# A change to a kernel

A Trainium2 kernel in Tile. Each change is traced through the code before it is run; then its result is given, and at the end why.

## The inputs

From the reference program:

~~~python
D_MODEL = 1024
BATCH = 1
SEQ = 256
DEPTH = 4
N_MIXERS = 4
N_HEADS = 8
HEAD_DIM = D_MODEL // N_HEADS
D_FF = 4 * D_MODEL
ROPE_THETA = 10000.0
NORM_EPS = 1e-6
NEG_INF = -1e30
NSA_KV_GROUPS = 2
NSA_HEADS_PER_GROUP = N_HEADS // NSA_KV_GROUPS
NSA_CMP_BLOCK = 32
NSA_CMP_STRIDE = 16
NSA_SEL_BLOCK = 64
NSA_SEL_TOPK = 16
NSA_WINDOW = 512
NSA_QBLOCK = 64
NSA_FORCE_BONUS = 1000.0
NSA_IN_DIM = N_HEADS * HEAD_DIM + 6 * NSA_KV_GROUPS * HEAD_DIM + 3 * N_HEADS
SB_QBLOCK = 128
CONV_WIDTH = 31
MOBA_BLOCK = 256
MOBA_TOPK = 3
MOBA_QBLOCK = 32
N_NSA = (DEPTH + 3) // 4
N_SB = (DEPTH + 2) // 4
N_CONV = (DEPTH + 1) // 4
N_MOBA = DEPTH // 4
kernel_name = 'hybrid_nsa_stickbreak_conformer_moba_trunk'
_drawn_inputs = setup_inputs
def setup_inputs(seed: int = 0) -> dict:
    key = jax.random.key(seed)
    keys = iter(jax.random.split(key, 32))
    def w(shape, fan_in):
        return jax.random.normal(next(keys), shape, jnp.float32) * (fan_in ** -0.5)
    def gain(shape):
        return 1.0 + 0.05 * jax.random.normal(next(keys), shape, jnp.float32)
    def small(shape, s):
        return s * jax.random.normal(next(keys), shape, jnp.float32)
    D, DH, L = D_MODEL, HEAD_DIM, NSA_CMP_BLOCK
    return {
        'x': jax.random.normal(next(keys), (BATCH, SEQ, D), jnp.float32),
        'attn_norm': gain((DEPTH, D)),
        'mlp_norm': gain((DEPTH, D)),
        'mlp_w_up': w((DEPTH, D, D_FF), D),
        'mlp_w_down': w((DEPTH, D_FF, D), D_FF),
        'nsa_w_in': w((N_NSA, D, NSA_IN_DIM), D),
        'nsa_q_norm': gain((N_NSA, DH)),
        'nsa_k_norm': gain((N_NSA, 3, DH)),
        'nsa_cmp_pos': small((N_NSA, 2, L, DH), 0.1),
        'nsa_w_cmp': w((N_NSA, 2, L, DH, DH), L * DH),
        'nsa_w_out': w((N_NSA, N_HEADS * DH, D), N_HEADS * DH),
        'sb_w_in': w((N_SB, D, 3 * N_HEADS * DH), D),
        'sb_w_out': w((N_SB, N_HEADS * DH, D), N_HEADS * DH),
        'conv_w_in': w((N_CONV, D, 2 * D), D),
        'conv_dw_w': w((N_CONV, CONV_WIDTH, D), CONV_WIDTH),
        'conv_dw_b': small((N_CONV, D), 0.02),
        'conv_ln_g': gain((N_CONV, D)),
        'conv_ln_b': small((N_CONV, D), 0.02),
        'conv_w_out': w((N_CONV, D, D), D),
        'moba_w_in': w((N_MOBA, D, 3 * N_HEADS * DH), D),
        'moba_q_norm': gain((N_MOBA, DH)),
        'moba_k_norm': gain((N_MOBA, DH)),
        'moba_w_out': w((N_MOBA, N_HEADS * DH, D), N_HEADS * DH),
    }
def setup_inputs(seed=0):
    import zlib
    import numpy as np
    out = dict(_drawn_inputs(seed))
    spreads = {}
    factors = {'nsa_q_norm': 3.948,
     'nsa_k_norm': 4.259,
     'conv_dw_b': 4.145,
     'conv_ln_g': 3.298,
     'conv_ln_b': 8.0,
     'moba_q_norm': 8.0,
     'moba_k_norm': 8.0}
    for name, (base, spread) in spreads.items():
        noise = np.random.default_rng([zlib.crc32(name.encode()), seed]).standard_normal(out[name].shape)
        drawn = base * np.exp(spread * noise) if base else spread * noise
        out[name] = __import__('jax').numpy.asarray(drawn.astype(out[name].dtype))
    for name, factor in factors.items():
        out[name] = (out[name] * factor).astype(out[name].dtype)
    return out
~~~

## The kernel

This version passes the check below. Parts that the changes do not touch are left out, as marked.

~~~python
import math
from contextlib import ExitStack
import numpy as np
import concourse.bass as bass
import concourse.tile as tile
from concourse import mybir
from concourse._compat import with_exitstack
F32 = mybir.dt.float32
F32R = mybir.dt.float32r
AF = mybir.ActivationFunctionType
ALU = mybir.AluOpType
AX = mybir.AxisListType
P = 128
S = 256
D = 1024
NT = S // P
KT = D // P
DFF = 4096
NH = 8
DH = 128
EPS = 1e-6
SCALE = DH ** -0.5
NEG = -1e30
CW = 31
NEG_SUM = -1e20
HU = 144
CONV_PLAN = (
# ... lines 28 to 30 left out
    (("stack", 3),),
    (("stack", 4), ("fetch", 0)),
    (("stack", 5), ("fetch", 1), ("pe", 0), ("taps", 4)),
    (("stack", 6), ("fetch", 2), ("pe", 1), ("taps", 5), ("pe", 2), ("taps", 6), ("split", 0)),
    (("stack", 7), ("fetch", 3), ("rows", 0), ("rows", 1), ("pe", 3), ("taps", 7), ("pe", 4), ("rows", 2), ("rows", 3),
     ("pe", 5), ("split", 1), ("pe", 6), ("rows", 4), ("rows", 5), ("pe", 7), ("rows", 6), ("rows", 7)),
)
FILL = 11
EARLY = 2
LATE = 8
STEPS = ((0, 1), (1, 1), (2, 2), (4, 2), (6, 2))
TURNS = (6,)
UNITS = ((4, 0), (4, 1)) + tuple((h, t) for t in range(2) for h in range(5, 8))
M1 = 3
LAG = 1
UPF = 2
FIRST = 4
NSA_CHUNKS = (
# ... lines 49 to 55 left out
NSA_BASE = {"q": 0, "kc": 1024, "vc": 1280, "ks": 1536, "vs": 1792, "kw": 2048, "vw": 2304, "gates": 2560}
class Norm:
    pass
@with_exitstack
def trunk(ctx: ExitStack, tc: tile.TileContext, A: dict, out: bass.AP):
    nc = tc.nc
    const = ctx.enter_context(tc.tile_pool(name="const", bufs=1))
    rawp = ctx.enter_context(tc.tile_pool(name="rawp", bufs=3))
    hlp = ctx.enter_context(tc.tile_pool(name="hlp", bufs=8))
    act = ctx.enter_context(tc.tile_pool(name="act", bufs=2))
    sm = ctx.enter_context(tc.tile_pool(name="sm", bufs=4))
    ps = ctx.enter_context(tc.tile_pool(name="ps", bufs=2, space=bass.MemoryType.PSUM))
    def bank(tag, name):
        return ps.tile([P, 512], F32, tag=tag, bufs=4 if tag == "B" else 2, name=name)
    def start_norm(i):
        n = Norm()
        n.g = gains[:, i]
        n.xT = act.tile([P, KT, 2, NT, P], F32R, tag="aT", name="xT")
        n.s2 = act.tile([P, S], F32, tag="s2", name="s2")
        return n
    def split(hi, lo, src):
        a = nc.scalar.copy(hi, src)
        return a, nc.vector.tensor_sub(lo, src, hi.bitcast(F32))
    def prep(n, m):
        gain_split(n, m)
        squares(n, m)
    def gain_split(n, m):
        hi = n.xT[:, m, 0].rearrange("p t c -> p (t c)")
        lo = n.xT[:, m, 1].rearrange("p t c -> p (t c)")
        nc.scalar.mul(hi, xr[:, m], n.g[:, m:m + 1])
        nc.vector.scalar_tensor_tensor(lo, xr[:, m], n.g[:, m:m + 1], hi.bitcast(F32), op0=ALU.mult, op1=ALU.subtract)
    def squares(n, m):
        if m == 0:
            nc.scalar.activation(n.s2, xr[:, m], AF.Square)
        else:
            sq = act.tile([P, S], F32, tag="sq", name="sq")
            nc.scalar.activation(sq, xr[:, m], AF.Square)
            nc.vector.tensor_add(n.s2, n.s2, sq)
    def token_stats(n, tag):
        o = bank(tag, "ms")
        for t in range(NT):
            nc.tensor.matmul(o[:, 2 * t:2 * t + 2], lhsT=n.s2[:, t * P:(t + 1) * P], rhs=mean[:, 0:2], start=t == 0,
                             stop=t == NT - 1, skip_group_check=True)
        n.me = sm.tile([P, NT], F32, tag="nme", name="nme")
        nc.vector.tensor_scalar(n.me, o[:, 0:2 * NT].rearrange("p (t c) -> p t c", c=2)[:, :, 0], EPS, None,
                                op0=ALU.add)
    def finish(m, o, n):
        nc.vector.tensor_add(xr[:, m], xr[:, m], o)
        prep(n, m)
    def rstd(n):
        r = sm.tile([P, NT], F32, tag="rstd", name="rstd")
        nc.gpsimd.tensor_tensor(r, n.me, nhalf[:, :NT], op=ALU.pow)
        return [r[:, t:t + 1] for t in range(NT)]
    def broadcast_rows(dst, cols, tag):
        o = bank(tag, "bc")
        for t in range(NT):
            nc.tensor.matmul(o[:, t * P:(t + 1) * P], lhsT=cols[t].to_broadcast([P, P]), rhs=ident, start=t == 0,
                             stop=t == NT - 1, skip_group_check=True)
        if dst is None:
            return o
        nc.scalar.copy(dst, o[:, :S])
    def piece(src, n, parts, before=None, raw=None):
        w = n // parts
        loaded = raw is not None
        if not loaded:
            raw = rawp.tile([P, 2048], F32, tag="raw", name="raw")
        if before is None and not loaded:
            nc.sync.dma_start(raw[:, :n], src)
        got = []
        for i in range(parts):
            wh = hlp.tile([P, 1024], F32R, tag="wh", name="wh")
            wl = hlp.tile([P, 1024], F32R, tag="wl", name="wl")
            r = raw[:, i * w:(i + 1) * w]
            if before is None:
                nc.scalar.copy(wh[:, :w], r)
                nc.vector.tensor_sub(wl[:, :w], r, wh[:, :w].bitcast(F32))
            else:
                for k in range(2):
                    h = slice(k * w // 2, (k + 1) * w // 2)
                    go = before()
                    nc.sync.dma_start(r[:, h], src[:, i * w + h.start:i * w + h.stop])
                    go()
                    nc.scalar.copy(wh[:, h], r[:, h])
                    nc.vector.tensor_sub(wl[:, h], r[:, h], wh[:, h].bitcast(F32))
            got.append((wh, wl))
        return got
    def col_chunk(w, off, width, before=None, halves=(0, 1), raw=None):
        views = []
        for half in halves:
            n = 4 * width
            for wh, wl in piece(w[:, off + half * n:off + (half + 1) * n], n, 2, before, None if half else raw):
                for k in range(2):
                    views.append((wh[:, k * width:(k + 1) * width], wl[:, k * width:(k + 1) * width]))
        return views
    waiting = []
    def flush():
        while waiting:
            waiting.pop(0)()
    def mm3(o, aT, kt, t, w, first, last):
        wh, wl = w
        nc.tensor.matmul(o, lhsT=aT[:, kt, 0, t, :], rhs=wh, start=first, stop=False)
        nc.tensor.matmul(o, lhsT=aT[:, kt, 0, t, :], rhs=wl, start=False, stop=False)
        nc.tensor.matmul(o, lhsT=aT[:, kt, 1, t, :], rhs=wh, start=False, stop=last)
    def proj(aT, views, width, tags):
        os_ = [bank(tag, "proj") for tag in tags]
        for kt in range(KT):
            if kt in TURNS and waiting:
                waiting.pop(0)()
            for t in range(NT):
                mm3(os_[t][:, :width], aT, kt, t, views[kt], kt == 0, kt == KT - 1)
        return os_
    def proj_T(aT, v, fs):
        os_ = [bank("B", "projT") for f in fs]
        for kt in range(KT):
            for part, width in enumerate((2 * S, S)):
                rhs = aT[:, kt] if part == 0 else aT[:, kt, 0]
                for o, f in zip(os_, fs):
                    nc.tensor.matmul(o[:, :width], lhsT=v[kt][part][:, f * P:(f + 1) * P], rhs=rhs,
                                     start=kt == 0 and part == 0, stop=kt == KT - 1 and part == 1)
        return os_
    def mm3_T(o, w, aT, kt, first, last):
        wh, wl = w
        nc.tensor.matmul(o, lhsT=wh, rhs=aT[:, kt, 0], start=first, stop=False, skip_group_check=True)
        nc.tensor.matmul(o, lhsT=wh, rhs=aT[:, kt, 1], start=False, stop=False, skip_group_check=True)
        nc.tensor.matmul(o, lhsT=wl, rhs=aT[:, kt, 0], start=False, stop=last, skip_group_check=True)
    class Acc:
        def __init__(self):
            self.b = {}
        def add(self, m, w, aT, kt, first, last):
            if m // 2 not in self.b:
                self.b[m // 2] = bank("AC"[m // 4], f"acc{m // 2}")
            fs = slice(m * P, (m + 1) * P)
            mm3_T(self.tile(m), (w[0][:, fs], w[1][:, fs]), aT, kt, first and m % 2 == 0, last)
        def tile(self, m):
            return self.b[m // 2][:, (m % 2) * S:(m % 2 + 1) * S]
    class Out:
        def __init__(self, aT, w, n, early=4):
            self.aT, self.n = aT, n
            self.w, self.src, self.raws = [], w, {}
            self.acc = Acc()
            if early:
                self.load(range(early))
        def load(self, parts):
            for i in parts:
                self.w += piece(self.src[:, i * 2048:(i + 1) * 2048], 2048, 2, raw=self.raws.get(i))
        def fetch(self, i, eng):
            self.raws[i] = rawp.tile([P, 2048], F32, tag="raw", name="raw")
            eng.dma_start(self.raws[i], self.src[:, i * 2048:(i + 1) * 2048])
        def go(self, kts, ms):
            last = KT - 1 in kts
            pairs = [(m, kt) for m in ms for kt in kts] if last else [(m, kt) for kt in kts for m in ms]
            for m, kt in pairs:
                self.acc.add(m, self.w[kt], self.aT, kt, kt == 0, kt == KT - 1)
                if kt == KT - 1:
                    finish(m, self.acc.tile(m), self.n)
    def mlp(i, n, nxt_i, side=None, raw=None):
        with tc.tile_pool(name=f"mlp{i}", bufs=2) as mp:
# ... lines 213 to 217 left out
            rinv = sm.tile([P, NT], F32, tag="rinv", name="rinv")
            if final:
                xs = [mp.tile([P, D], F32, tag=f"xs{t}", bufs=1, name=f"xs{t}") for t in range(NT)]
            def stats():
                token_stats(n, "B")
                nc.vector.reciprocal(rinv, n.me)
                if final:
                    for t in range(NT):
                        for c in range(2):
                            pt = bank("B", "xt")
                            for k in range(4):
                                nc.tensor.transpose(pt[:, k * P:(k + 1) * P], xr[:, 4 * c + k, t * P:(t + 1) * P],
                                                    ident)
                            nc.scalar.copy(xs[t][:, c * 512:(c + 1) * 512], pt)
            def add(t, h):
                y = mp.tile([P, 512], F32, tag="y", name="y")
                moved = nc.scalar.mul(y, rows[t, h], rinv[:, t:t + 1])
                def go():
                    pt = bank("A", "yT")
                    for k in range(4):
                        nc.tensor.transpose(pt[:, k * P:(k + 1) * P], y[:, k * P:(k + 1) * P], ident)
                    x = xr[:, 4 * h:4 * h + 4, t * P:(t + 1) * P]
                    nc.vector.tensor_add(x, x, pt.rearrange("p (a b) -> p a b", b=P))
                    if t == NT - 1:
                        for k in range(4):
                            gain_split(nxt, 4 * h + k)
                waiting.append(go)
                return moved
            def up(j):
                v = col_chunk(A[f"up{i}"], j * 4096, 512, raw=None if j else raw)
                s = mp.tile([P, 4, S], F32, tag="s", name="s")
                os_ = []
                for f in range(4):
# ... lines 251 to 253 left out
                    b = mp.tile([P, S], F32, tag="b", name="b")
                    nc.scalar.copy(b, o[:, S:])
                    nc.vector.tensor_add(s[:, f], o[:, :S], b)
                q = mp.tile([P, 4, S], F32, tag="q", name="q")
                nc.vector.scalar_tensor_tensor(q, s, 0.0, s, op0=ALU.max, op1=ALU.mult)
                u = mp.tile([P, 4, 2, NT, P], F32R, tag="u", name="u")
# ... lines 260 to 300 left out
    def gain_tables(eng, G, tabs, gains, gsw, n):
        st = rawp.tile([P, 2048], F32, tag="raw", name="tabs")
        g = st[:, :2 * n * DH].rearrange("p (i n d) -> p i n d", i=2, n=n)
        for i, a in enumerate((gains, gsw)):
            nc.sync.dma_start(g[:, i], bass.AP(tensor=a.tensor, offset=a.offset, ap=[[0, P], [DH, n], [1, DH]]))
        cs = st[:, 1024:].rearrange("p (t q i d) -> p t q i d", t=NT, q=2, i=2)
        nc.sync.dma_start(cs, tabs)
        for t in range(NT):
            for i in range(2):
                eng.tensor_tensor(G[:, t, i, 0], g[:, i, 0], cs[:, t, 0, i], op=ALU.mult)
                eng.tensor_tensor(G[:, t, i, 1:], g[:, i, 1:],
                                        cs[:, t, 1, i][:, None, :].to_broadcast([P, n - 1, DH]), op=ALU.mult)
    def swapped(a, nh):
        return bass.AP(tensor=a.tensor, offset=a.offset + 64, ap=[a.ap[0], [DH, nh], [-64, 2], [1, 64]])
    def head_sum(pool, v, nh, me, ss):
        sq = pool.tile([P, 4, DH], F32, tag="t2", bufs=3, name="sq")
        nc.scalar.activation(sq[:, :nh], v, AF.Square)
        nc.vector.tensor_reduce(ss, sq[:, :nh], axis=AX.X, op=ALU.add)
        nc.vector.tensor_scalar(ss, ss, me, None, op0=ALU.add)
    def head_scale(pool, v, nh, me, dst):
        ss = sm.tile([P, 4], F32, tag="ss", name="ss")
        head_sum(pool, v, nh, me, ss[:, :nh])
        nc.gpsimd.tensor_tensor(dst, ss[:, :nh], nhalf[:, :nh], op=ALU.pow)
    def head_scales(pool, os_, nh, he, joint=True):
        ss = sm.tile([P, NT, 4], F32, tag="ss2", name="ss2")
        got = []
        for t in range(NT):
            head_sum(pool, os_[t][:, :nh * DH].rearrange("p (h d) -> p h d", d=DH), nh, he[t], ss[:, t, :nh])
            if not joint:
                r = sm.tile([P, 4], F32, tag="rs", name="rs")
                nc.gpsimd.tensor_tensor(r[:, :nh], ss[:, t, :nh], nhalf[:, :nh], op=ALU.pow)
                got.append(r)
        if joint:
            rs = sm.tile([P, NT, 4], F32, tag="rs8", name="rs8")
# ... lines 335 to 338 left out
    def rope(pool, src, nh, g1, g2, shape4=None):
        m1 = pool.tile([P, 4, DH], F32, tag="m1", bufs=M1, name="m1")
        m2 = pool.tile([P, 4, DH], F32, tag="t2", bufs=3, name="m2")
# ... lines 342 to 355 left out
    def normed(pool, src, nh, rs):
        v = src.rearrange("p (h d) -> p h d", d=DH)
        qn = pool.tile([P, 4 * DH], F32, tag="t2", bufs=3, name="qn")
        nc.vector.tensor_tensor(qn[:, :nh * DH].rearrange("p (h d) -> p h d", d=DH), v,
                                rs[:, :nh, None].to_broadcast([P, nh, DH]), op=ALU.mult)
        return qn[:, :nh * DH]
    def head_eps(n):
        got = []
        for t in range(NT):
            e = sm.tile([P, 1], F32, tag="heps", name="heps")
            nc.vector.tensor_scalar(e, n.me[:, t:t + 1], DH * EPS, None, op0=ALU.mult)
            got.append(e)
        return got
    def nsa(n, first):
        aT = n.xT
        nxt = start_norm(4)
        with tc.tile_pool(name="nsa", bufs=1) as sp:
            G = sp.tile([P, NT, 2, 4, DH], F32, name="G")
            mks = sp.tile([P, 256], F32, name="mks")
            mk = sp.tile([P, 256], F32R, name="mk")
            diag2 = mk[:, None, :P].to_broadcast([P, 2, P])
            posT = sp.tile([P, 2, 32], F32, name="posT")
            qT = sp.tile([P, NH, S], F32, name="qT")
            kcat = sp.tile([P, 2, 544], F32, name="kcat")
            vv = sp.tile([P, NT, 2, 2, DH], F32, name="vv")
            gates = sp.tile([P, NT, NH, 3], F32, name="gates")
            rq = sp.tile([P, NT, NH], F32, name="rq")
            nrq = sp.tile([P, NT, NH], F32, name="nrq")
            vcmp = sp.tile([P, DH], F32, name="vcmp")
            wcmp = [sp.tile([P, P], F32, name=f"wcmp{i}") for i in range(3)]
            quarters = sp.tile([P, 32], F32, name="quarters")
            oT = act.tile([P, KT, 2, NT, P], F32R, tag="aT", name="oT")
            with tc.tile_pool(name="nsw", bufs=2) as wp:
                he, rx, nrx = [], [], []
                def stats():
                    token_stats(n, "B")
                    he.extend(head_eps(n))
                    rx.extend(rstd(n))
                    for t in range(NT):
                        r_ = sm.tile([P, 1], F32, tag="nrx", name="nrx")
                        nc.vector.tensor_scalar(r_, rx[t], -1.0, None, op0=ALU.mult)
                        nrx.append(r_)
                def transpose_to(dsts, srcs):
                    def go():
                        pt = bank("B", "pt")
                        for i, s_ in enumerate(srcs):
                            nc.tensor.transpose(pt[:, i * P:(i + 1) * P], s_, ident)
                        for d_, (a, b) in dsts:
                            v = pt[:, a * P:b * P].rearrange("p (a b) -> p a b", b=P)
                            if len(d_.shape) == 4:
                                v = v.rearrange("p a (n r) -> p a n r", r=16)
                            nc.scalar.copy(d_, v)
                    waiting.append(go)
                def queries(t, src, h0, nh):
                    v = src.rearrange("p (h d) -> p h d", d=DH)
                    head_scale(wp, v, nh, he[t], rq[:, t, h0:h0 + nh])
                    r = rope(wp, src, nh, G[:, t, 0, 0:1].to_broadcast([P, nh, DH]),
                             G[:, t, 1, 0:1].to_broadcast([P, nh, DH]))
                    nc.vector.tensor_scalar(nrq[:, t, h0:h0 + nh], rq[:, t, h0:h0 + nh], -1.0, None, op0=ALU.mult)
                    transpose_to([(qT[:, h0:h0 + nh, t * P:(t + 1) * P], (0, nh))], [r[:, h] for h in range(nh)])
                kcT = wp.tile([P, 2, 16, 36], F32, tag="kcT", bufs=1, name="kcT")
# ... lines 417 to 420 left out
                def chunk(ci):
                    width = (offs[ci + 1] - offs[ci]) // 8
                    if ci == 0:
                        views = col_chunk(A["nsa_w"], 0, width, first)
                        for m in range(KT):
                            squares(n, m)
                        ahead.extend(col_chunk(A["nsa_w"], offs[1], width, None, (0,)))
                        gain_tables(nc.vector, G, A["rope"], A["nsa_gain"], A["nsa_gsw"], 4)
                    elif ci == 1:
                        views = ahead + col_chunk(A["nsa_w"], offs[1], width, None, (1,))
                    else:
                        views = col_chunk(A["nsa_w"], offs[ci], width)
                    os_ = proj(aT, views, width, "AC")
                    for t in range(NT):
                        o = os_[t]
                        ts_ = slice(t * P, (t + 1) * P)
                        if not he:
                            stats()
                        if t == 0 and ci < 2:
                            rs = head_scales(wp, os_, 2 + 2 * ci, he)
                        if ci == 0:
                            kn = normed(wp, o[:, :256], 2, rs[t])
                            r = rope(wp, kn, 2, G[:, t, 0, 1:2].to_broadcast([P, 2, DH]),
                                     G[:, t, 1, 1:2].to_broadcast([P, 2, DH]))
                            vc = wp.tile([P, 2, DH], F32, tag="vc", name="vc")
                            nc.scalar.mul(vc, o[:, 256:].rearrange("p (a b) -> p a b", b=P), rx[t])
                            cols = [kcT[:, kv, :, 1 + 16 * t:17 + 16 * t].rearrange("p r (n g) -> p g n r", g=2)
                                    for kv in range(2)]
                            transpose_to([(cols[0], (0, 2)), (cols[1], (2, 4))],
                                         [r[:, 0], r[:, 1], vc[:, 0], vc[:, 1]])
                        elif ci == 1:
                            kn = normed(wp, o, 4, rs[t])
                            g1, g2 = ([G[:, t, i, 2 + k:3 + k].to_broadcast([P, 2, DH]) for k in range(2)]
                                      for i in range(2))
                            r = rope(wp, kn, 4, g1, g2, True)
                            base = 288 * t
                            transpose_to([(kcat[:, :, base:base + P], (0, 2)),
                                          (kcat[:, :, base + P:base + 2 * P], (2, 4))], [r[:, h] for h in range(4)])
                        elif ci == 2:
                            queries(t, o, 0, 4)
                        elif ci == 5:
                            queries(t, o[:, :384], 5, 3)
                        else:
                            g = ci - 3
                            nc.scalar.mul(vv[:, t, :, g], o[:, :256].rearrange("p (a b) -> p a b", b=P), rx[t])
                            if ci == 3:
                                gt = gates[:, t].rearrange("p a b -> p (a b)")
                                nc.scalar.activation(gt, o[:, 256:280], AF.Exp, scale=nrx[t])
                                nc.vector.tensor_scalar(gt, gt, 1.0, None, op0=ALU.add)
                            else:
                                queries(t, o[:, 256:384], 4, 1)
                def tables():
                    nc.sync.dma_start(mks, A["nsa_mask"])
                    nc.vector.tensor_copy(mk, mks)
                    nc.gpsimd.tensor_copy(identr, ident)
                    nc.sync.dma_start(posT, A["nsa_pos"])
                    nc.sync.dma_start(quarters, A["cmp_sum"])
                    nc.gpsimd.memset(kcT[:, :, :, 34:36], 0.0)
                    for z in [vcmp] + wcmp:
                        nc.gpsimd.memset(z, 0.0)
                    nc.gpsimd.tensor_copy(kcT[:, :, :, 0:34:33], posT.rearrange("p k (a r) -> p k r a", a=2))
                def compress(kv):
                    pc = bank("B", "pc")
                    for hf in range(2):
                        raw = rawp.tile([P, 2048], F32, tag="raw", name="rawc")
                        nc.sync.dma_start(raw, A["nsa_cmp"][:, kv, hf * 2048:(hf + 1) * 2048])
                        for k in range(16):
                            r, a = divmod(k, 2)
                            j = 64 * a + 32 * (r % 2)
                            nc.tensor.matmul(pc[j:j + 32, :DH], lhsT=kcT[:, kv, 8 * hf + r, 3 * a:3 * a + 32],
                                             rhs=raw[:, k * DH:(k + 1) * DH], start=hf == 0 and r < 2,
                                             stop=hf == 1 and r >= 6, skip_group_check=True)
                    part = wp.tile([P, DH], F32, tag="part", name="part")
                    nc.scalar.copy(part, pc[:, :DH])
                    pt = bank("B", "pt")
                    if kv == 0:
                        nc.tensor.matmul(pt[:, :32], lhsT=part, rhs=quarters, start=True, stop=True)
                        for g in range(2):
                            nc.scalar.copy(kcat[:, g, 256:288], pt[:, :32])
                    else:
                        nc.tensor.matmul(pt[:32, :DH], lhsT=quarters, rhs=part, start=True, stop=True)
                        nc.scalar.copy(vcmp[:32], pt[:32, :DH])
                def scores(h, t):
# ... lines 504 to 507 left out
                    mx = sm.tile([P, 3], F32, tag="mx", name="mx")
                    if t == 0:
                        s0 = bank("B", "sc")
                        nc.tensor.matmul(s0[:, 256:288], lhsT=identr, rhs=mk[:, P + 32 * g:][:, :32],
                                         start=True, stop=False, skip_group_check=True)
                        nc.tensor.matmul(s0[:, :256], lhsT=identr, rhs=diag2, start=False, stop=False,
                                         skip_group_check=True)
                        nc.tensor.matmul(s0[:, :288], lhsT=q, rhs=kcat[:, g, :288], start=False, stop=True,
                                         skip_group_check=True)
                        nc.vector.tensor_reduce(mx[:, 0:2], s0[:, :256].rearrange("p (a b) -> p a b", b=P),
                                                axis=AX.X, op=ALU.max)
                        views = [s0[:, :P], s0[:, P:256], s0[:, 256:288]]
                    else:
                        kb = kcat[:, g]
                        views = []
                        for br in range(2):
                            s0 = bank("B", f"sc{br}")
                            nc.tensor.matmul(s0[:, P:256], lhsT=identr, rhs=mk[:, :P], start=True, stop=False,
                                             skip_group_check=True)
                            if br == 0:
                                nc.tensor.matmul(s0[:, 256:288], lhsT=identr, rhs=mk[:, P + 64 + 32 * g:][:, :32],
                                                 start=False, stop=False, skip_group_check=True)
                                nc.tensor.matmul(s0[:, 256:288], lhsT=q, rhs=kb[:, 256:288], start=False, stop=False,
                                                 skip_group_check=True)
                                cmp_view = s0[:, 256:288]
                            rhs = bass.AP(tensor=kb.tensor, offset=kb.offset + br * P,
                                          ap=[kb.ap[0], [288, 2], [1, P]])
                            nc.tensor.matmul(s0[:, :256], lhsT=q, rhs=rhs, start=False, stop=True,
                                             skip_group_check=True)
                            nc.vector.tensor_reduce(mx[:, br:br + 1], s0[:, :256], axis=AX.X, op=ALU.max)
                            views.append(s0[:, :256])
                        views.append(cmp_view)
                    nc.vector.tensor_reduce(mx[:, 2:3], views[2], axis=AX.X, op=ALU.max)
                    nm = sm.tile([P, 3], F32, tag="nm", name="nm")
                    nc.vector.tensor_scalar(nm, mx, NEG_SUM, nr, op0=ALU.max, op1=ALU.mult)
                    pr = wp.tile([P, 544], F32, tag="pr", bufs=4, name="pr")
                    sums = sm.tile([P, 3], F32, tag="sums", name="sums")
# ... lines 545 to 547 left out
                    co = sm.tile([P, 3], F32, tag="co", name="co")
# ... lines 549 to 555 left out
                def mix(h, t, pr):
                    g = h // 4
                    nb = 1 + t
                    w = nb * P
                    pp = bank("C", "pp")
                    for i in range(2 * nb):
                        nc.tensor.transpose(pp[:, i * P:(i + 1) * P], pr[:, i * P:(i + 1) * P], ident)
                    PT = wp.tile([P, 4, P], F32, tag="PT", bufs=3, name="PT")
                    nc.scalar.copy(PT[:, :2 * nb], pp[:, :2 * w].rearrange("p (a b) -> p a b", b=P))
                    po = bank("C", "po")
                    nc.tensor.transpose(po[:32, :P], pr[:, 2 * w:2 * w + 32], ident)
                    PTc = wcmp[0]
                    wcmp.append(wcmp.pop(0))
                    nc.scalar.copy(PTc[:32], po[:32, :P])
                    ov = po[:, P:256]
                    for k in range(2 * nb):
                        nc.tensor.matmul(ov, lhsT=vv[:, k % nb, k // nb, g], rhs=PT[:, k], start=k == 0, stop=False)
                    nc.tensor.matmul(ov, lhsT=vcmp, rhs=PTc, start=False, stop=True)
                    split(oT[:, h, 0, t], oT[:, h, 1, t], ov)
                def attend(units, first=None):
                    held = []
                    for i, (h, t) in enumerate(units):
                        if first and i in first:
                            first[i]()
                        held.append((h, t, scores(h, t)))
                        if i >= LAG:
                            mix(*held.pop(0))
                    for u in held:
                        mix(*u)
                chunk(0)
                tables()
                chunk(1)
                chunk(2)
                compress(0)
                chunk(3)
                flush()
                attend([(h, t) for t in range(NT) for h in range(4)], {1: lambda: compress(1)})
                chunk(4)
                chunk(5)
                attend(UNITS, {1: lambda: waiting.pop(0)(), 2: flush})
                o = Out(oT, A["nsa_wo"], nxt)
                o.go(range(4), range(4))
                o.go(range(4, 8), range(4))
                o.go(range(4), range(4, 8))
                o.go(range(4, 8), range(4, 8))
        return nxt
    def stick(n):
        aT = n.xT
        nxt = start_norm(5)
        with tc.tile_pool(name="sb", bufs=1) as sp, tc.tile_pool(name="sbw", bufs=2) as wp:
            mkr = sp.tile([P, P], F32R, name="mkr")
            tri = sp.tile([P, 2, P], F32R, name="tri")
            st = wp.tile([P, 384], F32, tag="e", bufs=3, name="st")
            nc.sync.dma_start(st, A["sb_tri"])
            nc.vector.tensor_copy(mkr, st[:, :P])
            nc.vector.tensor_copy(tri, st[:, P:].rearrange("p (a b) -> p a b", b=P))
            qT = sp.tile([P, NH, S], F32, name="qT")
            kT = sp.tile([P, NH, S], F32, name="kT")
            vv = sp.tile([P, NT, D], F32, name="vv")
            rbc = sp.tile([P, S], F32, name="rbc")
            rx = []
            def stats():
                token_stats(n, "C")
                rx.extend(rstd(n))
                broadcast_rows(rbc, rx, "C")
            oT = act.tile([P, KT, 2, NT, P], F32R, tag="aT", name="oT")
            def heads_T(col, dst, h0, scale):
# ... lines 623 to 625 left out
                for f in range(4):
# ... lines 627 to 631 left out
                    b = wp.tile([P, S], F32, tag="b", name="b")
                    nc.scalar.copy(b, o[:, S:])
                    nc.vector.tensor_add(b, o[:, :S], b)
                    nc.vector.scalar_tensor_tensor(dst[:, h0 + f], b, scale, rbc, op0=ALU.mult, op1=ALU.mult)
            def values(col, hf):
                v = col_chunk(A["sb_w"], col * 4096, 512)
                os_ = proj(aT, v, 512, "AC")
                for t in range(NT):
                    nc.scalar.mul(vv[:, t, hf * 512:(hf + 1) * 512], os_[t], rx[t])
            def logits(h):
                z = bank("B", "z")[:, :384]
                nc.tensor.matmul(z[:, :S], lhsT=identr, rhs=mkr[:, None, :].to_broadcast([P, 2, P]), start=True,
                                 stop=False, skip_group_check=True)
                nc.tensor.matmul(z[:, P:], lhsT=kT[:, h, :P], rhs=qT[:, h], start=False, stop=False,
                                 skip_group_check=True)
                nc.tensor.matmul(z[:, :P], lhsT=kT[:, h, P:], rhs=qT[:, h, P:], start=False, stop=True,
                                 skip_group_check=True)
                e = wp.tile([P, 384], F32, tag="e", bufs=3, name="e")
                nc.scalar.activation(e, z, AF.Abs)
                nc.scalar.activation(e, e, AF.Exp, scale=-1.0)
                nc.scalar.activation(e, e, AF.Ln, bias=1.0)
                s_ = wp.tile([P, 384], F32, tag="sp", bufs=2, name="sp_")
                nc.vector.scalar_tensor_tensor(s_, z, 0.0, e, op0=ALU.max, op1=ALU.add)
                parts = wp.tile([P, 2, 384], F32R, tag="parts", bufs=4, name="parts")
# ... lines 656 to 658 left out
            def weights(z, parts):
                for i in range(2):
                    nc.tensor.matmul(z, lhsT=tri[:, 0], rhs=parts[:, i], start=False, stop=False,
                                     skip_group_check=True)
                    nc.tensor.matmul(z[:, S:], lhsT=tri[:, 1], rhs=parts[:, i, :P], start=False, stop=i == 1,
                                     skip_group_check=True)
                a = wp.tile([P, 384], F32, tag="a", bufs=4, name="a")
                nc.scalar.activation(a, z, AF.Exp)
                return a
            def mix(h, a):
                ov = bank("B", "ov")
                hs = slice(h * DH, (h + 1) * DH)
                nc.tensor.matmul(ov[:, :S], lhsT=vv[:, 0, hs], rhs=a[:, P:], start=True, stop=False)
                nc.tensor.matmul(ov[:, P:S], lhsT=vv[:, 1, hs], rhs=a[:, :P], start=False, stop=True)
                split(oT[:, h, 0], oT[:, h, 1], ov[:, :S].rearrange("p (t c) -> p t c", c=P))
# ... lines 674 to 691 left out
    def taps_tile(ch):
        w = tapp.tile([P, 8, 4, 32], F32, tag="taps", bufs=4, name="taps")
        nc.vector.tensor_tensor(w.rearrange("p g m (e q) -> p (g m e) q", q=16),
                                eye[:, None, :].to_broadcast([P, 64, 16]),
                                tp[:, ch, :, None].to_broadcast([P, 64, 16]), op=ALU.mult)
        taps[ch] = w
    def conv(n):
        aT = n.xT
        nxt = start_norm(6)
        with tc.tile_pool(name="cv", bufs=1) as sp, tc.tile_pool(name="cvw", bufs=2) as wp, \
                tc.tile_pool(name="cvd", bufs=2, space=bass.MemoryType.DRAM) as dp:
            cw = sp.tile([P, KT, 4], F32, name="cw")
            nc.sync.dma_start(cw, A["conv_small"])
            up = sp.tile([P, KT, 2, HU], F32, name="upad")
            nc.vector.memset(up[:, :, :, :15], 0.0)
            nc.vector.memset(up[:, :, :, 15 + P:], 0.0)
            us = sp.tile([P, KT, S], F32, name="us")
            st6 = sp.tile([P, KT, 6], F32, name="st6")
            mv = sp.tile([P, NT, 2], F32, name="mv")
            rbc = sp.tile([P, S], F32, name="rbc")
            oT = act.tile([P, KT, 2, NT, P], F32R, tag="aT", name="oT")
            ust, uc = {}, {}
            def stack(ch):
                dr = dp.tile([2, P, HU], F32, tag="dr", name="dr")
                last[:1] = [nc.scalar.dma_start(dr.rearrange("e p y -> p e y"), up[:, ch])]
                n = 8 * HU - 4
                st = wp.tile([P, 8 * HU], F32, tag="st", bufs=5, name="st")
                for e in range(2):
                    last[3] = nc.gpsimd.dma_start(st[64 * e:64 * e + 64, :n],
                                                  bass.AP(tensor=dr.tensor, offset=dr.offset + e * P * HU,
                                                          ap=[[8 * HU, 16], [1, 4], [1, n]]))
                ust[ch] = st
            def on_pe(ch):
                st = ust.pop(ch)
                o = bank("B", "cv")
                for h in range(2):
                    for m in range(4):
                        for c in range(4):
                            x = (4 * h + c) * HU + 4 * m
                            nc.tensor.matmul(o[32 * c:32 * c + 32, h * P:(h + 1) * P], lhsT=taps[ch][:, 4 * h + c, m],
                                             rhs=st[:, x:x + P], start=m == 0, stop=m == 3, skip_group_check=True)
                uc[ch] = wp.tile([P, 2, P], F32, tag="uc", bufs=3, name="uc")
                last[2] = nc.vector.tensor_tensor(uc[ch], o[:, :S].rearrange("p (h j) -> p h j", h=2),
                                        cw[:, ch, 0:2, None].to_broadcast([P, 2, P]), op=ALU.add)
            def by_token(ch):
                u = uc.pop(ch)
                pt = bank("AC"[ch % 2], "uT")
                for h in range(2):
                    nc.tensor.transpose(pt[:, h * P:(h + 1) * P], u[:, h], ident)
                nc.vector.bn_stats(st6[:, ch], pt[:, :S].rearrange("p (g e q) -> p g q e", e=2, q=16))
                nc.scalar.copy(us[:, ch], pt[:, :S])
# ... lines 743 to 745 left out
            def split_out(i):
                with tc.issue_after(last[1].ins), tc.issue_after(last[2].ins):
                    outs[0].load([i])
            def fetch(i):
                k = 0 if i < 3 else 3
                with tc.issue_after(last[k].ins):
                    outs[0].fetch(i, nc.gpsimd if k else nc.scalar)
            def run(work):
                for kind, what in work:
                    {"stack": stack, "pe": on_pe, "rows": by_token, "fetch": fetch, "split": split_out,
                 "taps": taps_tile}[kind](what)
            def gate(ch, o):
                ab = wp.tile([P, 2, S], F32, tag="ab", name="ab")
                nc.vector.tensor_tensor(ab, o.rearrange("p (a b) -> p a b", a=2),
                                        rbc[:, None, :].to_broadcast([P, 2, S]), op=ALU.mult)
                last[1] = nc.scalar.activation(ab[:, 1], ab[:, 1], AF.Sigmoid)
                a, b = (ab[:, i].rearrange("p (j e) -> p e j", e=2) for i in range(2))
                last[2] = nc.vector.tensor_mul(up[:, ch, :, 15:15 + P], a, b)
                run(CONV_PLAN[ch])
# ... lines 765 to 770 left out
                def products(f, kts):
                    for i in range(2):
                        fs = slice((2 * i + f) * P, (2 * i + f + 1) * P)
                        for kt in kts:
                            for m, (wi, xi) in enumerate(((0, 0), (0, 1), (1, 0))):
                                nc.tensor.matmul(os_[f][:, i * S:(i + 1) * S], lhsT=v[kt][wi][:, fs],
                                                 rhs=aT[:, kt, xi], start=kt == 0 and m == 0 and i == 0,
                                                 stop=kt == KT - 1 and m == 2, skip_group_check=True)
# ... lines 779 to 795 left out
            rs = sm.tile([P, NT], F32, tag="rstd", name="rs")
# ... lines 797 to 801 left out
            for c0, w in STEPS:
                h = slice(c0, c0 + w)
                un = wp.tile([P, 2, NT, P], F32, tag="ab", name="un")
# ... lines 805 to 809 left out
                ac = wp.tile([P, 2, S], F32, tag="ac", name="ac")
# ... lines 811 to 823 left out
            raw = rawp.tile([P, 2048], F32, tag="raw", name="raw")
# ... lines 825 to 829 left out
    def moba(n):
        aT = n.xT
        nxt = start_norm(7)
        with tc.tile_pool(name="mb", bufs=1) as sp:
            G = sp.tile([P, NT, 2, 2, DH], F32, name="G")
            qT = sp.tile([P, NH, S], F32, name="qT")
            kT = sp.tile([P, NH, S], F32, name="kT")
            vv = sp.tile([P, NT, D], F32, name="vv")
            mkr = sp.tile([P, P], F32R, name="mkr")
            rq = sp.tile([P, NT, NH], F32, name="rq")
            oT = act.tile([P, KT, 2, NT, P], F32R, tag="aT", name="oT")
            with tc.tile_pool(name="mbw", bufs=2) as wp:
                st = wp.tile([P, 384], F32, tag="p2", bufs=4, name="st")
                he, rx = [], []
                def stats():
                    token_stats(n, "B")
                    he.extend(head_eps(n))
                    rx.extend(rstd(n))
                def heads(col, dst, h0, ty):
# ... lines 849 to 854 left out
                    for t in range(NT):
# ... lines 856 to 867 left out
                        def go(r=r, t=t):
                            pt = bank("B", "pt")
                            for h in range(4):
                                nc.tensor.transpose(pt[:, h * P:(h + 1) * P], r[:, h], ident)
                            nc.scalar.copy(dst[:, h0:h0 + 4, t * P:(t + 1) * P], pt.rearrange("p (a b) -> p a b", b=P))
                        waiting.append(go)
                def values(col, hf):
                    v = col_chunk(A["moba_w"], col * 4096, 512)
                    os_ = proj(aT, v, 512, "AC")
                    for t in range(NT):
                        nc.scalar.mul(vv[:, t, hf * 512:(hf + 1) * 512], os_[t], rx[t])
                def weights(h):
                    sc = bank("B", "sc")
                    nc.tensor.matmul(sc[:, P:384], lhsT=identr, rhs=mkr[:, None, :].to_broadcast([P, 2, P]), start=True,
                                     stop=False, skip_group_check=True)
                    nc.tensor.matmul(sc[:, :S], lhsT=qT[:, h, P:], rhs=kT[:, h], start=False, stop=False,
                                     skip_group_check=True)
                    nc.tensor.matmul(sc[:, S:384], lhsT=qT[:, h, :P], rhs=kT[:, h, :P], start=False, stop=True,
                                     skip_group_check=True)
                    nm = sm.tile([P, 2], F32, tag="nm", name="nm")
                    parts = ((1, slice(0, S)), (0, slice(S, 384)))
                    for t, sl in parts:
                        nc.vector.tensor_reduce(nm[:, t:t + 1], sc[:, sl], axis=AX.X, op=ALU.max)
                    nc.vector.scalar_tensor_tensor(nm, nm, -1.0, rq[:, :, h], op0=ALU.mult, op1=ALU.mult)
                    p = wp.tile([P, 384], F32, tag="p2", bufs=4, name="p")
                    sums = sm.tile([P, 2], F32, tag="sums", name="sums")
# ... lines 894 to 900 left out
                def turned(p):
                    pp = bank("B", "pp")
                    for i, c in enumerate((S, 0, P)):
                        nc.tensor.transpose(pp[:, i * P:(i + 1) * P], p[:, c:c + P], ident)
                    pT = wp.tile([P, 384], F32, tag="pT", bufs=4, name="pT")
                    nc.scalar.copy(pT, pp[:, :384])
                    return pT
                def mix(h, pT):
                    ov = bank("B", "ov")
                    hs = slice(h * DH, (h + 1) * DH)
                    nc.tensor.matmul(ov[:, :S], lhsT=vv[:, 0, hs], rhs=pT[:, :S], start=True, stop=False)
                    nc.tensor.matmul(ov[:, P:S], lhsT=vv[:, 1, hs], rhs=pT[:, S:], start=False, stop=True)
                    split(oT[:, h, 0], oT[:, h, 1], ov[:, :S].rearrange("p (t c) -> p t c", c=P))
                heads(0, kT, 0, 1)
                heads(1, qT, 0, 0)
                values(2, 0)
                flush()
                p = [weights(h) for h in range(4)]
                heads(3, kT, 4, 1)
                pT = [turned(x) for x in p]
                heads(4, qT, 4, 0)
                for h in range(4):
                    mix(h, pT[h])
                flush()
                p = [weights(h) for h in range(4, 8)]
                values(5, 1)
                o = Out(oT, A["moba_wo"], nxt)
                pT = []
                for kt in range(4):
                    o.go([kt], range(8))
                    pT.append(turned(p[kt]))
                for h in range(4):
                    mix(4 + h, pT[h])
                o.go(range(4, 8), range(8))
        return nxt
    xr = const.tile([P, KT, S], F32, name="xr")
    gains = const.tile([P, 8, KT], F32, name="gains")
    ident = const.tile([P, P], F32, name="ident")
    nc.scalar.dma_start(gains, A["norms"])
    nc.scalar.dma_start(ident, A["ident"])
    nhalf = const.tile([P, 4], F32, name="nhalf")
    nc.vector.memset(nhalf, -0.5)
    mean = const.tile([P, P], F32, name="mean")
    nc.vector.memset(mean, 1.0 / D)
    n = start_norm(0)
    feats = list(range(KT))
    def load_x():
        m = feats.pop(0)
        if m < 2 or m % 2 == 0:
            ms = slice(m, m + (1 if m < 2 else 2))
            nc.sync.dma_start(xr[:, ms], A["x"][:, ms])
        return lambda: gain_split(n, m)
    o = bank("C", "warm")
    for _ in range(10):
        nc.tensor.matmul(o[:, :P], lhsT=mean, rhs=mean, start=True, stop=True)
    identr = const.tile([P, P], F32R, name="identr")
    n = nsa(n, load_x)
    n = mlp(0, n, 1)
    n = stick(n)
    taps = {}
    with tc.tile_pool(name="taps", bufs=1) as tapp:
        tp = tapp.tile([P, KT, 64], F32, name="tp")
        nc.sync.dma_start(tp, A["conv_taps"])
        eye = tapp.tile([P, 16], F32, name="eye")
        nc.sync.dma_start(eye, A["eye16"])
        n = mlp(1, n, 2, lambda j: taps_tile(j) if j < 4 else None)
        n, raw = conv(n)
    n = mlp(2, n, 3, None, raw)
    n = moba(n)
    mlp(3, n, None)
def _chunks(w, cols):
    out = []
    for c in cols:
        a = np.concatenate([w[:, i:j] for i, j in c], axis=1)
        out.append(a.reshape(KT, P, -1).transpose(1, 0, 2).reshape(P, -1))
    return np.ascontiguousarray(np.concatenate(out, axis=1))
def _even(n, width=512):
    return [[(i, i + width)] for i in range(0, n, width)]
def _constants():
# ... lines 980 to 1005 left out
    return {
        "cmp_sum": quarters.reshape(P, 32),
        "ident": np.eye(P, dtype=np.float32), "rope": rope, "causal": causal,
        "nsa_mask": np.ascontiguousarray(mask.astype(np.float32)), "sb_tri": tri.astype(np.float32),
    }
def _layout(x):
# ... lines 1012 to 1032 left out
    a["nsa_pos"] = np.ascontiguousarray(f["nsa_cmp_pos"][0].transpose(2, 0, 1))
    a["nsa_cmp"] = np.ascontiguousarray(
        f["nsa_w_cmp"][0].reshape(2, 2, 16, DH, DH).transpose(3, 0, 2, 1, 4).reshape(P, 2, -1))
    thirds = [[(b + 512 * h, b + 512 * h + 512)] for h in range(2) for b in (0, 1024, 2048)]
# ... lines 1037 to 1051 left out
    a["eye16"] = np.tile(np.repeat(np.eye(16, dtype=np.float32), 4, axis=0), (2, 1))
# ... lines 1053 to 1056 left out
def kernel(**inputs):
# ... lines 1058 to 1061 left out
    aps = {k[3:]: nc.dram_tensor(k, v.shape, mybir.dt.from_np(v.dtype), kind="ExternalInput").ap()
           for k, v in arrays.items()}
    out = nc.dram_tensor("out", (S, D), F32, kind="ExternalOutput").ap()
# ... lines 1065 to 1071 left out
~~~

## The check

Each version is built for the chip and then run in the instruction-level simulator with its race detector on. The run must end, and the outputs must be finite and agree with the reference within bounds. A version can fail by a data race, a semaphore race, a deadlock, NaN or inf, wrong values, a read of memory that it has not written, or a refusal by the build. The simulator fills memory that was never written with NaN and refuses most reads of bytes that still belong to an earlier tile. Tile gives a tile its slot at its first write; tiles of one tag take their slots in the order in which the code first writes them, while other ready work may be reordered; a deadlock over slots is found when the kernel is built.

## Change 1, to the kernel above

~~~diff
--- before.py
+++ after.py
@@ -479,17 +479,21 @@
                     for z in [vcmp] + wcmp:
                         nc.gpsimd.memset(z, 0.0)
                     nc.gpsimd.tensor_copy(kcT[:, :, :, 0:34:33], posT.rearrange("p k (a r) -> p k r a", a=2))
+                held = nxt.xT.rearrange("p k s t c -> p (k s t c)").bitcast(F32)
+                def fetch(kv):
+                    for hf in range(2):
+                        h = slice(hf * 2048, (hf + 1) * 2048)
+                        nc.sync.dma_start(held[:, h], A["nsa_cmp"][:, kv, h])
                 def compress(kv):
                     pc = bank("B", "pc")
                     for hf in range(2):
-                        raw = rawp.tile([P, 2048], F32, tag="raw", name="rawc")
-                        nc.sync.dma_start(raw, A["nsa_cmp"][:, kv, hf * 2048:(hf + 1) * 2048])
                         for k in range(16):
                             r, a = divmod(k, 2)
                             j = 64 * a + 32 * (r % 2)
                             nc.tensor.matmul(pc[j:j + 32, :DH], lhsT=kcT[:, kv, 8 * hf + r, 3 * a:3 * a + 32],
-                                             rhs=raw[:, k * DH:(k + 1) * DH], start=hf == 0 and r < 2,
-                                             stop=hf == 1 and r >= 6, skip_group_check=True)
+                                             rhs=held[:, (16 * hf + k) * DH:(16 * hf + k + 1) * DH],
+                                             start=hf == 0 and r < 2, stop=hf == 1 and r >= 6,
+                                             skip_group_check=True)
                     part = wp.tile([P, DH], F32, tag="part", name="part")
                     nc.scalar.copy(part, pc[:, :DH])
                     pt = bank("B", "pt")
@@ -585,8 +589,10 @@
                 chunk(0)
                 tables()
                 chunk(1)
+                fetch(0)
                 chunk(2)
                 compress(0)
+                fetch(1)
                 chunk(3)
                 flush()
                 attend([(h, t) for t in range(NT) for h in range(4)], {1: lambda: compress(1)})
~~~

### Trace

1. The hunks, in the diff's order.
 - Hunk 1a adds `held`, an F32 view of `nxt.xT` (pool `act`, tag "aT", `bufs=2`), flattened to [P, 4096].
 - Hunk 1b adds `fetch(kv)`: two DMAs on the sync queue, 2048 columns each, into `held`.
 - Hunk 1c removes from `compress` the `rawp` tile `rawc` (tag "raw", three slots) and its DMA; the matmul's `rhs` becomes a slice of `held`. Bank `pc` (tag "B") keeps its use.
 - Hunk 2 calls `fetch(0)` after `chunk(1)` and `fetch(1)` after `compress(0)`.

2. Shape and index of `held`. `nxt.xT` is `[P, KT, 2, NT, P]`, so 8*2*2*128 = 4096 elements per partition, 16 KiB. The view flattens contiguous dims. `fetch` writes columns 0..2047 and 2048..4095. The source `A["nsa_cmp"]` is laid out by `.reshape(P, 2, -1)`, from 2*2*16*128*128*128 elements over 128*2 rows, that is 4096 per row. The reads are `(16 * hf + k) * DH`: first 0:128, a middle trip hf=1, k=0 reads 2048:2176, and the last hf=1, k=15 reads 3968:4096. This is the same column that the removed `raw[:, k * DH:...]` held for half hf. The index is right.

3. Operand legality. The DMA moves F32 into an F32 view, so no cast is needed on the sync queue. The matmul has `lhsT` from `kcT` (F32) and `rhs` F32, both in SBUF, as with the old `raw`. Later, `gain_split` writes `nxt.xT` afresh as F32R through `nc.scalar.mul(hi, ...)` and `scalar_tensor_tensor(lo, ...)` before `mlp` multiplies with it, so no weight bytes survive into that layer.

4. Names. `held` is also assigned in `attend` as `held = []`. Does that replace the view that `compress` reads? The assignment is inside `attend`, so it is local there; `compress` closes over the name in `nsa`. `fetch` in `nsa` is likewise separate from `conv`'s. Neither name collides.

5. Order of the DMAs against the matmuls. `fetch(0)` writes, `compress(0)` reads, `fetch(1)` overwrites the same bytes, and `compress(1)` reads. All are accesses of one tile, so Tile tracks write-then-read and read-then-overwrite, and puts the waits in. `compress(1)` runs inside the first `attend` at i=1, after `fetch(1)` in the code. The removed `rawc` tiles take with them only their own slot waits on tag "raw". No race is visible here.

6. Slots of tag "aT". Three tiles of this tag are needed in `nsa`: `n.xT` (alias `aT`), `nxt.xT`, and `oT`, declared `act.tile([P, KT, 2, NT, P], F32R, tag="aT", name="oT")`. The pool says `bufs=2`. A slot is given at the first write, so the order of the first writes matters.
 - Before the change: `n.xT` is first written by `gain_split(n, m)` from `load_x`, in `chunk(0)`. `oT` is first written by `split(oT[:, h, 0, t], ...)` in the first `mix`. `nxt.xT` is first written by `finish` -> `prep` -> `gain_split`, from `o.go(range(4, 8), range(4))`. By then the last reader of `n.xT`, `proj(aT, ...)` of `chunk(5)`, is past, so its slot can be released.
 - After the change: `n.xT` takes slot 0 in `chunk(0)`; `nxt.xT` takes slot 1 at `fetch(0)`; `oT` comes third, at the first `mix`, and must wait for one of the two.

7. Which slot can `oT` get, and when? Slot 1 holds `nxt.xT`, which is written in `finish` at the end of `nsa` and read by the following `mlp`. `finish` runs on the results of `Out(oT, ...)`, which themselves need `oT`; slot 1 cannot come free before `oT` is written. Slot 0 holds `n.xT`. Its readers are the `proj(aT, views, width, "AC")` calls of chunks 0 to 5. Chunks 4 and 5 stand after the first `attend` in the code:
 `attend([(h, t) for t in range(NT) for h in range(4)], {1: lambda: compress(1)})`, then `chunk(4)`, `chunk(5)`.
 So the release of slot 0 depends on the matmuls of `chunk(5)`.

8. Could the scheduler simply run chunks 4 and 5 early, ahead of the blocked `split`? That needs their PSUM banks. `proj` takes `bank("A")` for t=0 and `bank("C")` for t=1; tag "C" has 2 slots. `mix` takes two "C" tiles, `pp` and `po`, in that code order. Eight units in the first `attend` make 16 "C" tiles before `chunk(4)`'s tile, and tiles of one tag are first written in code order.
 - Mix 1: `pp1` takes a C slot and is released once `PT` is copied. `po1` takes the other. `split` has to read `ov = po[:, P:256]` and write `oT`; it waits for the slot of `oT`. `po1` stays held.
 - Mix 2: `pp2` takes the slot that `pp1` left and frees it after its copy. `po2` takes it. Its `split` also writes `oT`, so `po2` stays held.
 - Mix 3: `pp3` finds both C slots held by `po1` and `po2`. It waits.
 - The C tile of `chunk(4)` comes behind `pp3`, `po3` and so on to `po8`. It never gets a bank.

9. The cycle, closed: `oT`'s slot waits for the release of `n.xT`; that waits for `proj` of chunks 4 and 5; the t=1 tile of `chunk(4)` waits for a "C" bank behind `pp3`; `pp3` waits for `po1` or `po2`; these wait for `split`, which waits for `oT`'s slot. No reordering of ready work breaks it, since the slot counts and the order within the tag are fixed.

10. Could `nxt.xT` fail to be written before `oT`? `fetch(0)` stands before `chunk(2)`, well ahead of any `mix`, in code order; both have tag "aT", so the order of their first writes is that of the code. `fetch(0)`'s DMA needs only a free slot 1, which nothing has used before in this first layer. It therefore takes it on every schedule.

11. Remaining place: the partly hidden `scores` and `head_scales` do not change the count; the lines that set it are `start_norm`, `bank`, `mix`, `proj` and the order of calls, all printed.

12. Weighing. The data would be right, the operands legal and the accesses ordered, but the tag "aT" now needs three live tiles in two slots. The cycle is certain and is met while slots are assigned, before any numeric result. Forecast: the build stops with a deadlock over slots.

Verdict before the run: it deadlocks (chance of passing: 3 in 100).

### Result

The version deadlocked.

~~~text
DeadlockException: Deadlock detected!
Tile wh_1498 (needed by I-1500, InstTensorCopy from kernel.py::130) is waiting for a slot of tag 'wh' (without tag= or offset=, a tile's tag is its name) of pool 'hlp' (bufs=8); all of that tag's slots are held by wh_1000, wh_1004, wh_1010, wh_1014, wh_1096, wh_1100, wh_1106, wh_1110.
Tile oT_117 (needed by I-755, InstTensorCopy from kernel.py::77) is waiting for a slot of tag 'aT' of pool 'act' (bufs=2); all of that tag's slots are held by xT_83, xT_97.
Tile pp_808 (needed by I-809, InstMatmult from kernel.py::566) is waiting for a slot of tag 'C' of pool 'ps' (bufs=2); all of that tag's slots are held by po_749, po_781.
Tile raw_1526 (needed by I-1527, InstDMACopy from kernel.py::123) is waiting for a slot of tag 'raw' (without tag= or offset=, a tile's tag is its name) of pool 'rawp' (bufs=3); all of that tag's slots are held by raw_1496, raw_1506, raw_1516.
Tile pr_913 (needed by I-915, InstActivation from kernel.py::550) is waiting for a slot of tag 'pr' (without tag= or offset=, a tile's tag is its name) of pool 'nsw' (bufs=4); all of that tag's slots are held by pr_766, pr_798, pr_835, pr_872.
Tile pt_1152 (needed by I-1153, InstMatmult from kernel.py::402) is waiting for a slot of tag 'B' of pool 'ps' (bufs=4); all of that tag's slots are held by sc0_900, sc0_941, sc1_906, sc1_947.
If the tiles on a line above must be live at the same time, raise bufs= for their tag or give some of them another tag.
  line 1073, in kernel: with tile.TileContext(nc) as tc:
~~~

## Trying a fix

Steps 6 to 9 found this fault. The message shows xT_83 and xT_97 in both 'aT' slots, oT_117 waiting, and po_749 and po_781 blocking pp_808. The held view must use oT, whose storage is needed before nxt.xT's.

~~~diff
--- before.py
+++ after.py
@@ -480,5 +480,5 @@
                         nc.gpsimd.memset(z, 0.0)
                     nc.gpsimd.tensor_copy(kcT[:, :, :, 0:34:33], posT.rearrange("p k (a r) -> p k r a", a=2))
-                held = nxt.xT.rearrange("p k s t c -> p (k s t c)").bitcast(F32)
+                held = oT.rearrange("p k s t c -> p (k s t c)").bitcast(F32)
                 def fetch(kv):
                     for hf in range(2):
~~~

fetch(0) now gives oT the second slot, and nxt.xT waits until finish, after chunk(5). With LAG = 1, compress(1) stands before the first mix, so its reads precede every split write; both fetches do too. Each split half later rewrites its bytes as F32R, over all h and t. No space is added. The remaining risk is a dtype check on a tile written first as F32 and later read as F32R; passing looks likely. Chance of passing: 88 in 100.

The patched version was refused by the build.

~~~text
DOES NOT COMPILE: [INTERNAL_ERROR] [NCC_INLA001] Unhandled exception with message: === BIR verification failed ===
Reason: Instruction output is consumed by FP32r matmult I-1537 but is not rounded to FP32r
Instruction: I-422
Opcode: DMACopy
Instruction Source: (DMACopy: I-422)Source Kernel "kernel:"File "kernel.py",line 486
Output index: 0
Argument AP:
Access Pattern: [[4096,128],[1,2048]]
Offset: 0
Memory Location: {oT_117}@SB<0,133024>(128x16384)#Internal DebugInfo: <oT_117||[128, 8, 2, 2, 128]>
[cut]
~~~

### A second try, on top of the first

The run shows that the first try's patch fell short: the slot deadlock is no longer reported, but the build refuses the kernel. I-422, from the DMA on line 486 in fetch, writes 2048 columns as plain F32 into oT_117, [128, 8, 2, 2, 128] or 16384 bytes per partition. FP32r matmult I-1537 reads that same memory location, likely one of Out's mm3_T products. The check names the location, so the later rounded writes by split do not excuse the DMA. The view of nxt.xT in the change would mix the dtypes likewise. The repair has to give the weights a tile of their own, used only as F32, without a third live slot: tag 'aT' can hold it between the first fetch and the first split.

~~~diff
--- before.py
+++ after.py
@@ -480,5 +480,5 @@
                         nc.gpsimd.memset(z, 0.0)
                     nc.gpsimd.tensor_copy(kcT[:, :, :, 0:34:33], posT.rearrange("p k (a r) -> p k r a", a=2))
-                held = oT.rearrange("p k s t c -> p (k s t c)").bitcast(F32)
+                held = act.tile([P, 4096], F32, tag="aT", name="held")
                 def fetch(kv):
                     for hf in range(2):
~~~

Only DMAs write held and only F32 matmuls read it, so no FP32r matmult consumes its location. Its 4096 * 4 = 16384 bytes match the tag's size. First writes run n.xT, held, oT, nxt.xT: held is released after compress(1), which stands before mix(0) and needs nothing from it; nxt.xT follows chunk(5). At most two are live. The risks are a dtype check that follows addresses and a hidden slot interaction; both look small. Chance of passing: 88 in 100.

The patched version passed the check.

The build accepted the patched version and the run passed; it was not run on a chip. The pass bears out that the four tiles fit the two slots of tag "aT", and that weights in an F32 tile of their own are accepted. By the printed code, `held` and then `oT` use one slot in turn, and `nxt.xT` follows `n.xT` in the other, since `oT` is still being read at the first `finish`. The patch cures both faults. Both early fetches stay; what goes is the borrowing of `nxt.xT`, and the first `split` now waits for `compress(1)`. The first try's "must use oT" is false: the separate tile `held` served.

## Why change 1 failed

The deciding rule comes from the stated check: a tile gets its slot at its first write, and tiles of one tag take theirs in code order. The passing kernel was protected because `nxt.xT` was first written in `finish`, after `oT` and after the last reader of `n.xT`.

The first try's run showed a second rule, from the build's verification: the output of a DMA from an input, such as I-422, that an FP32r matmult consumes has to be rounded to FP32r by the instruction that writes it. A plain F32 DMA into a tile that is later consumed so is refused, even where `split` rewrites those bytes afterwards. The removed `rawc` tiles kept to this rule, since only F32 matmuls read them, and the separate `held` keeps to it again.

On a chip. The build stops while the instructions are being ordered, so no program exists and nothing reaches a chip.

The trace in hindsight. Steps 6 to 9 decided it: three "aT" tiles in two slots, and a cycle through the two "C" banks.

Step 2 is false in one count: "2*2*16*128*128*128 elements over 128*2 rows". The array holds 2*2*16*128*128 = 1,048,576 elements, and over 256 rows that is 4096 each, so the 4096 stands. The other counts recompute: 8 units give 16 "C" tiles, and `held` has 4096 columns, or 16 KiB.

Step 3 argued that `gain_split` rewrites the tile as F32R, and step 12 called the operands legal. The first try's run refused the same mix of writes on `oT`, rewritten as F32R by `split`. The view of `nxt.xT` would likely meet the same refusal, but the deadlock stopped the build first, so no run tested it.

The first message settles that no reordering let chunks 4 and 5 release `n.xT`. The patched version ran with the same columns and the same order of fetches and reads, and its values passed. No deciding step rested on left-out lines.

To carry over. When a change writes a tile earlier to borrow its space, list the tiles of its tag in first-write order against `bufs`, and check whether the last reader of the oldest one can run without the tile that now comes last. Check also that each writer of a tile suits the dtype in which its matmuls read it; a separate tile of the same tag can share the slot in turn without mixing the two.
